# A change to a kernel

A Trainium2 kernel in raw Bass. Each change is traced through the code before it is run; then its result is given, and at the end why.

## The inputs

From the reference program:

~~~python
D_MODEL = 2048
BATCH = 1
SEQ = 256
DEPTH = 1
CTX_LEN = 256
GRID_W = 64
ATTN_HEADS = 8
ATTN_HEAD_DIM = 64
ATTN_VALUE_DIM = 2 * ATTN_HEAD_DIM
ATTN_WIDTH = ATTN_HEADS * ATTN_VALUE_DIM
QK_WIDTH = 2 * ATTN_HEADS * ATTN_HEAD_DIM
ROPE_THETA = 10000.0
Q_BLOCK = 128
POOL_WINDOWS = (2, 4, 8, 16)
POOL_GROUPS = len(POOL_WINDOWS)
POOL_WIDTH = D_MODEL // 2
POOL_GROUP_DIM = POOL_WIDTH // POOL_GROUPS
N_BRANCHES = 2
D_FF = 4 * D_MODEL
EPS = 1e-6
Q_OFF = 0
K_OFF = Q_OFF + QK_WIDTH
V_OFF = K_OFF + QK_WIDTH
P_OFF = V_OFF + ATTN_WIDTH
G_OFF = P_OFF + POOL_WIDTH
IN_WIDTH = G_OFF + N_BRANCHES * D_MODEL
DEPTH_2 = 2
N_MIXERS = 3
HEAD_DIM = 64
ROPE_DIM = HEAD_DIM // 4
ROPE_THETA_2 = 500000.0
NORM_EPS = 1e-5
A_HEADS = D_MODEL // HEAD_DIM
A_KV_HEADS = A_HEADS // 8
A_GROUP = A_HEADS // A_KV_HEADS
A_WIDTH = A_HEADS * HEAD_DIM
A_KV_WIDTH = A_KV_HEADS * HEAD_DIM
A_IN = 2 * A_WIDTH + 2 * A_KV_WIDTH
A_WINDOW = 128
A_QBLOCK = 128
B_HEADS = D_MODEL // HEAD_DIM
def setup_inputs(seed=0):
    out = dict(first_inputs(seed))
    for name, value in second_inputs(seed + 1).items():
        if name != "x":
            out[name + "_2"] = value
    return out
def setup_inputs(seed=0):
    import zlib
    import numpy as np
    out = dict(_drawn_inputs(seed))
    spreads = {}
    factors = {'q_norm_w': 4.414,
     'k_norm_w': 3.638,
     'lambda_q1': 8.0,
     'lambda_q2': 3.935,
     'norm_w_2': 8.0,
     'final_norm_w_2': 2.784,
     'a_sinks_2': 8.0,
     'b_cmp_k_pos_2': 8.0,
     'b_cmp_k_w1_2': 3.632,
     'b_cmp_k_w2_2': 3.637,
     'b_cmp_v_pos_2': 6.603}
    for name, (base, spread) in spreads.items():
        noise = np.random.default_rng([zlib.crc32(name.encode()), seed]).standard_normal(out[name].shape)
        drawn = base * np.exp(spread * noise) if base else spread * noise
        out[name] = __import__('jax').numpy.asarray(drawn.astype(out[name].dtype))
    for name, factor in factors.items():
        out[name] = (out[name] * factor).astype(out[name].dtype)
    return out
~~~

## The kernel

This version passes the check below. Parts that the changes do not touch are left out, as marked.

~~~python
from contextlib import ExitStack
import concourse.bass as bass
import concourse.mybir as mybir
import numpy as np
F32, F32R, I32 = mybir.dt.float32, mybir.dt.float32r, mybir.dt.int32
ACT = mybir.ActivationFunctionType
ALU = mybir.AluOpType
AX = mybir.AxisListType
P = 128
D = 2048
KT = D // P
NW = 512
UK = 4
L = 256
# ... lines 15 to 19 left out
HD = 64
# ... lines 21 to 29 left out
UNIT, GROUP = {}, {}
# ... lines 31 to 37 left out
FRONT_PRODUCTS = [(b, rows) for b, (name, _) in enumerate(FRONT) for rows in range(2 if name in "kv" else 1)]
# ... lines 39 to 75 left out
def plus(base, step, i):
    return base if i is None else base + step * i
def dit_kernel(nc, a, out):
    ctx = ExitStack()
    sb = lambda n, s, d=F32: ctx.enter_context(nc.sbuf_tensor(n, s, d))
    sem = lambda n: ctx.enter_context(nc.semaphore(n))
    v3 = lambda ap, n: ap.rearrange("p (t n) -> p t n", n=n)
    raw = sb("raw", [P, 4, UK, NW])
    whi = sb("whi", [P, 2, UK, NW], F32R)
    wlo = sb("wlo", [P, 2, UK, NW], F32R)
    xhi = sb("xhi", [P, KT, L], F32R)
    xlo = sb("xlo", [P, KT, L], F32R)
# ... lines 88 to 93 left out
    with nc.sbuf_tensor("front2", [P, 12288], F32), nc.sbuf_tensor("chi", [P, 4, L], F32R) as chi, \
            nc.sbuf_tensor("clo", [P, 4, L], F32R) as clo:
        pass
    arena = sb("arena", [P, 16384])
    res, rows, big = arena[:, 0:4096], arena[:, 4096:8192], arena[:, 8192:16384]
# ... lines 99 to 196 left out
    acc = ctx.enter_context(nc.psum_tensor("acc", [P, 4, NW], F32))
    turn = ctx.enter_context(nc.psum_tensor("turn", [P, 2, NW], F32))
    aux = ctx.enter_context(nc.psum_tensor("aux", [P, 2, NW], F32))
# ... lines 200 to 202 left out
    hi_ready, lo_ready = sem("hi_ready"), sem("lo_ready")
    units_used, cond_used, shared_done = sem("units_used"), sem("cond_used"), sem("shared_done")
# ... lines 205 to 243 left out
    def front_destination(p):
        b, rows = FRONT_PRODUCTS[p % 12]
        name, j = FRONT[b]
        return front_out[name, rows][:, :, j * NW:(j + 1) * NW]
    def front_done(eng, p):
        (quarter, n) = divmod(p, 12)
        b, rows = FRONT_PRODUCTS[n]
# ... lines 251 to 253 left out
        else:
            eng.wait_ge(units_used, 2 * (8 * quarter + b) + 2)
# ... lines 256 to 271 left out
    def _(sp):
        count = {"load": 0, "plain": 0, "mod": 0}
        def load(kind, src, narrow=False):
# ... lines 275 to 277 left out
            if n >= 4:
                before = LOADS[0:n - 3]
                if before[-1] == "plain":
                    sp.wait_ge(lo_ready, 2 * before.count("plain"))
# ... lines 282 to 342 left out
        for t, half, through, n in ((0, 0, final_act, 1), (0, 1, final_act, 2), (1, 0, final_dve, 1), (1, 1, final_act, 3)):
            cols = slice(half * W1, (half + 1) * W1)
            sp.wait_ge(through, n)
            sp.dma_start(out[t * P:(t + 1) * P, cols], rows3[:, t, cols]).then_inc(out_sent, 16)
        sp.wait_ge(out_sent, 64)
    @block.gpsimd
    def _(pool):
# ... lines 350 to 374 left out
        def root(n, width, i=None, per=0, first=0):
            pool.wait_ge(mean_ready, plus(n + 1, per, i))
# ... lines 377 to 395 left out
        for n in range(4):
            cols = slice(n * NW, (n + 1) * NW)
            if n:
                pool.wait_ge(units_used, 2 * (UNIT["wo"] + 4 * n - 2))
            pool.dma_start(res3[:, :, cols], a["x"].rearrange("(t p) n -> p t n", p=P)[:, :, cols]).then_inc(x_in[n], 16)
# ... lines 401 to 407 left out
        at = ATTN["a"]
# ... lines 409 to 425 left out
        for g in range(KVG):
            if g:
                pool.wait_ge(round_summed, 2 * g)
            pool.tensor_tensor(v3(v_wide, HD), v_all[:, g * HD:(g + 1) * HD].unsqueeze(1).to_broadcast([HG * NC, HG, HD]),
                               same_head.unsqueeze(2).to_broadcast([HG * NC, HG, HD]), ALU.mult).then_inc(v_wide_ready, 1)
# ... lines 431 to 435 left out
    def _(act):
# ... lines 437 to 439 left out
        def split_halves(first, n, i=None, per=0, loads=0):
            loads = loads or per
            for k, half in ((h // 2, h % 2) for h in range(first, first + n)):
                if k < UNITS:
# ... lines 444 to 446 left out
                    if k >= 2:
                        act.wait_ge(units_used, plus(2 * k - 3 + half, 2 * per, i))
                    on = slice(half * UK // 2, (half + 1) * UK // 2)
                    act.activation(whi[:, k % 2, on], raw[:, n % 4, on], ACT.Copy).then_inc(hi_ready, 1)
        def split(u, n, i=None, per=0, loads=0):
            split_halves(2 * u, 2 * n, i, per, loads)
        def group_done(last, i=None, per=0):
            act.wait_ge(units_used, plus(2 * last + 2, 2 * per, i))
        def banks(g):
            return acc[:, 2 * (g % 2):2 * (g % 2) + 2, :]
        def build(g, k, dst, scale=None, shift=None, i=None, per=0):
            bank = turn[:, g % 2, :]
            act.wait_ge(turned, plus(g + 1, per, i))
            out2 = dst[:, k:k + 2, :].rearrange("p k n -> p (k n)")
            if scale is None:
                act.activation(out2, bank, ACT.Copy).then_inc(hi_rounded, 1)
# ... lines 463 to 491 left out
        def front_build(n):
            quarter, rows, pair = n // 4, n // 2 % 2, n % 2
# ... lines 494 to 499 left out
            if rows:
                act.wait_ge(units_used, 16 * quarter)
            for c in range(2):
                kt = 4 * quarter + 2 * pair + c
# ... lines 504 to 546 left out
        u0, g0 = UNIT["att"], GROUP["att"]
# ... lines 548 to 556 left out
        def round_up(g):
            src = dT[:, 2 * g:2 * g + 2, :] if g < 4 else heads[:, 2 * g - 8:2 * g - 6, :]
            act.wait_ge(units_used, 2 * (UNIT["up"] - 4 + 2 * (g // 4) + 1) + 2)
# ... lines 560 to 563 left out
            act.activation(xhi[:, 2 * g:2 * g + 2, :], src, ACT.Copy).then_inc(up_hi, 1)
        for h in range(HEADS1):
# ... lines 566 to 598 left out
            act.activation(modrow2, acc[:, 2, :], ACT.Copy).then_inc(modrow_ready, 1)
# ... lines 600 to 608 left out
        u0 = UNIT["up"]
# ... lines 610 to 614 left out
        def squares(n, group, junk, tiles=range(T)):
            cols = slice(n * NW, (n + 1) * NW)
# ... lines 617 to 623 left out
        def build_rows(g, t, k, dst):
# ... lines 625 to 627 left out
            for n in range(4):
                on = slice(n * P, (n + 1) * P)
# ... lines 630 to 640 left out
        u0 = 2 * UNIT["mlp"]
# ... lines 642 to 654 left out
        def quarter(e, u0, b0, loads=16):
# ... lines 656 to 695 left out
        def copy_norm(n, at):
            act.wait_ge(norm_turned, n + 1)
            act.activation(at["norm"], aux[:, 1, 0:L], ACT.Copy).then_inc(norm_copied, 1)
        u0 = UNIT["a_in"]
# ... lines 700 to 718 left out
        def attention(name):
# ... lines 720 to 722 left out
            first = 2 * UNIT[at["z"]]
# ... lines 724 to 777 left out
        u0, g0 = UNIT["b_att"], GROUP["b_att"]
        for n in range(4):
# ... lines 780 to 790 left out
            if n < 3:
                scaled(kv6[:, :, n * NW:(n + 1) * NW], banks(g0 + n), ACT.Copy, norm).then_inc(acc_freed, 1)
            else:
                act.activation(gT, banks(g0 + 3)[:, 0, 0:L], ACT.Copy).then_inc(gT_ready, 1)
        def step(kind, n):
# ... lines 796 to 814 left out
            elif kind == "out":
                act.wait_ge(cmp_out, n + 1)
                if n == 0:
                    for c in range(2):
                        on = slice(c * HD, (c + 1) * HD)
# ... lines 820 to 823 left out
        for u in range(16):
            split(u0 + 13 + u + 2, 1)
            if u == 0:
                act.wait_ge(gates_turned, 1)
                scaled(gate_b, v3(banks(g0 + 3)[:, 1, 0:L], P)[:, :, 0:B_GATES], ACT.Sigmoid, norm).then_inc(acc_freed, 1)
            if u in STEPS:
                step(*STEPS[u])
            if u % 4 == 3:
                group_done(u0 + 13 + u)
                scaled(q2[:, :, u // 4 * NW:(u // 4 + 1) * NW], banks(g0 + u // 4), ACT.Copy, norm_q).then_inc(acc_freed, 1)
# ... lines 834 to 846 left out
    def _(dve):
# ... lines 848 to 850 left out
        def split_halves(first, n, i=None, per=0):
            for k, half in ((h // 2, h % 2) for h in range(first, first + n)):
                if k < UNITS:
                    on = slice(half * UK // 2, (half + 1) * UK // 2)
                    dve.wait_ge(hi_ready, plus(2 * k + 1 + half, 2 * per, i))
                    dve.tensor_tensor(wlo[:, k % 2, on], raw[:, LOAD_OF_UNIT[k] % 4, on], whi[:, k % 2, on].bitcast(F32), ALU.subtract)\
                       .then_inc(lo_ready, 1)
        def split(u, n, i=None, per=0):
            split_halves(2 * u, 2 * n, i, per)
        def group_done(last, i=None, per=0):
            dve.wait_ge(units_used, plus(2 * last + 2, 2 * per, i))
        def banks(g):
            return acc[:, 2 * (g % 2):2 * (g % 2) + 2, :]
        def build(g, k, hi, lo, scale=None, shift=False, i=None, per=0):
            dve.wait_ge(hi_rounded, plus(g + 1, per, i))
            bank = turn[:, g % 2, :]
            flat = lambda x: x[:, k:k + 2, :].rearrange("p k n -> p (k n)")
            if shift:
                dve.tensor_tensor(flat(lo), mtmp[:, g % 2, :], flat(hi).bitcast(F32), ALU.subtract).then_inc(xt_ready, 1)
            elif scale is None:
                dve.tensor_tensor(flat(lo), bank, flat(hi).bitcast(F32), ALU.subtract).then_inc(xt_ready, 1)
# ... lines 872 to 876 left out
        def left_operand_of_conditions():
            sc = silu_c[:, :, :].rearrange("p c k -> p k c")
            dve.memset(cflat[:, 2 * KT:], 0.0).then_inc(modw_ready, 1)
# ... lines 880 to 908 left out
        def front_build(n):
            to = 2 * (n % 2) + (0 if n // 2 % 2 else 4 * (n // 4))
            hi, lo = (chi, clo) if n // 2 % 2 else (xhi, xlo)
            dve.wait_ge(hi_rounded, n + 1)
            flat = lambda x: x[:, to:to + 2, :].rearrange("p k n -> p (k n)")
            dve.tensor_tensor(flat(lo), mtmp[:, n % 2, :], flat(hi).bitcast(F32), ALU.subtract).then_inc(xt_ready, 1)
# ... lines 915 to 948 left out
        def mean_squares(h, i):
# ... lines 950 to 952 left out
            dve.tensor_scalar(mean[:, 0:12], mean[:, 0:12], 1.0 / HD, EPS1, ALU.mult, ALU.add).then_inc(mean_ready, 1)
# ... lines 954 to 999 left out
        u0 = UNIT["att"]
        def low_up(g):
            dve.wait_ge(up_hi, g + 1)
            src = dT[:, 2 * g:2 * g + 2, :] if g < 4 else heads[:, 2 * g - 8:2 * g - 6, :]
            dve.tensor_tensor(xlo[:, 2 * g:2 * g + 2, :], src, xhi[:, 2 * g:2 * g + 2, :].bitcast(F32), ALU.subtract).then_inc(up_ready, 1)
        def head(h, i, last=False):
            def probabilities(t):
                dve.wait_ge(scores1, plus(t + 1, T, h))
                link(dve.tensor_reduce(lam[:, 0:2], turn[:, :, :], AX.X, ALU.max), i)
                dve.tensor_scalar(lam[:, 0:2], lam[:, 0:2], -(HD ** -0.5), None, ALU.mult).then_inc(max1, 1)
# ... lines 1010 to 1044 left out
            dve.tensor_copy(modcol[:, bass.ds(h * 8, 8)], acc[:, 3, 0:8]).then_inc(modcol_taken, 1)
# ... lines 1046 to 1066 left out
        def sum_rows(total, c, k, tiles, i=None):
# ... lines 1068 to 1070 left out
            for kk in tiles:
                kt = UK * k + kk
# ... lines 1073 to 1086 left out
        for i in range(4):
            u0 = UNIT["up"] + 4 * i
            cols = slice(i * NW, (i + 1) * NW)
# ... lines 1090 to 1102 left out
            dve.tensor_tensor(rows3[:, :, cols], upa, upb, ALU.add).then_inc(acc_freed, 1)
            split(u0 + 5, 1)
        SUMMED_WITH = {3: 8, 4: 9, 6: 10, 7: 11, 8: 12, 10: 13, 11: 14, 12: 15}
        for n in range(4):
# ... lines 1107 to 1124 left out
            cols = slice(n * NW, (n + 1) * NW)
            if n < 3:
                group_done(u0 + 3)
                link(dve.tensor_tensor(gated_out, banks(n), bc(ga_b[:, cols].unsqueeze(1), [P, T, NW]), ALU.mult))
                dve.wait_ge(x_in[n], 16)
                dve.tensor_tensor(res3[:, :, cols], res3[:, :, cols], gated_out, ALU.add).then_inc(acc_freed, 1)
                split_halves(2 * (u0 + 5) + 1, 1)
        def add_rows(t):
            link(dve.tensor_tensor(gated_out[:, t, :], banks(3)[:, t, :], ga_b[:, cols], ALU.mult))
            if t == 0:
                dve.wait_ge(x_in[3], 16)
            return dve.tensor_tensor(res3[:, t, cols], res3[:, t, cols], gated_out[:, t, :], ALU.add)
        def norm_rows(t, n):
            part = slice(n * NW, (n + 1) * NW)
            dve.wait_ge(rstd_ready, RMS["mlp"] + t + 1)
            dve.tensor_scalar(rows3[:, t, part], res3[:, t, part], rstd[:, t:t + 1], None, ALU.mult).then_inc(normed, 1)
        def build_rows(g, t, k):
            tok = slice(t * P, (t + 1) * P)
            dve.wait_ge(hi_rounded, BUILD["mlp"] + g + 1)
            dve.tensor_tensor(xlo[:, k:k + 4, tok], v3(mtmp[:, g % 2, :], P), xhi[:, k:k + 4, tok].bitcast(F32), ALU.subtract)\
# ... lines 1145 to 1167 left out
        for g in range(4, 8):
            build(BUILD["mlp"] + g, 2 * g, xhi, xlo, shift=True)
# ... lines 1170 to 1173 left out
        def quarter(e, u0, g0, b0, s0, last=False, conditions=False):
# ... lines 1175 to 1179 left out
            def square(n):
                dve.wait_ge(acc_freed, plus(g0 + n + 1, 6, e))
                part = hid[:, :, n * NW:(n + 1) * NW]
                dve.tensor_tensor(part, part, part, ALU.mult).then_inc(squared, 1)
            def hidden(g):
                build(b0 + g, 2 * g, hhi, hlo, i=e, per=4)
# ... lines 1186 to 1188 left out
            if last:
# ... lines 1190 to 1200 left out
            if last:
                add_condition(6)
                add_condition(7)
            for n in range(4):
# ... lines 1205 to 1208 left out
                if last and n:
                    for g in (2 * n - 2, 2 * n - 1):
                        build(BUILD["a"] + g, 2 * g, xhi, xlo, norm_a)
                split(u0 + 11 + 2 * n, 1, e, 16)
                group_done(u0 + 9 + 2 * n, e, 16)
                cols = slice(n * NW, (n + 1) * NW)
                part = yacc[:, :, cols]
# ... lines 1216 to 1218 left out
                if last:
                    dve.wait_ge(modcol_taken, 1 + CONDITIONS1 + 16)
                    dve.wait_ge(acc_freed, g0 + 2 + n + 1)
                    link(dve.tensor_tensor(part, part, bc(gm_b[:, cols].unsqueeze(1), [P, T, NW]), ALU.mult))
                    dve.tensor_tensor(res3[:, :, cols], res3[:, :, cols], part, ALU.add).then_inc(res_done, 1)
            if not last:
                split(u0 + 18, 1, e, 16)
        def norms(n, root):
# ... lines 1227 to 1230 left out
            dve.tensor_scalar(norm_q[:, :], rstd[:, 0:T], HD ** -0.5, None, ALU.mult)
# ... lines 1232 to 1238 left out
        quarter(None, UNIT["mlp"] + 7 * 16, GROUP["mlp"] + 7 * 6, BUILD["hidden"] + 7 * 4, 14, last=True)
        split(UNIT["a_in"] + 2, 1)
        for g in (6, 7):
            build(BUILD["a"] + g, 2 * g, xhi, xlo, norm_a)
# ... lines 1243 to 1256 left out
        def twice(src):
            src = src.rearrange("p t (g d) -> p t g d", g=KVG)
            dve.tensor_copy(kdup[:, :, :, 0:HD], src)
            dve.tensor_copy(kdup[:, :, :, HD:P], src).then_inc(dup_ready, 1)
# ... lines 1261 to 1275 left out
        def attention(name):
# ... lines 1277 to 1279 left out
            first = 2 * UNIT[at["z"]]
            gate3 = v3(at["gate"], L)
            def half_gate(g):
                group_done(UNIT[at["z"]] + 4 * g + 3)
                dve.wait_ge(norm_copied, z0 // KVG + 1)
                dve.tensor_tensor(v3(at["half"][g], L), acc[:, 2:4, :].rearrange("p b (c n) -> p (b c) n", c=2),
                                  bc(at["norm"].unsqueeze(1), [P, 4, L]), ALU.mult).then_inc(acc_freed, 1)
# ... lines 1287 to 1289 left out
            def maxima(q):
# ... lines 1291 to 1298 left out
                for c in range(2):
                    for u in range(2):
                        k = 2 * c + u
                        h = g * HG + 4 * i + 2 * u + c
                        dve.tensor_tensor_reduce(out=prob[:, c, u, :], in0=acc[:, c, u * keys:(u + 1) * keys], in1=at["masks"][t],
# ... lines 1304 to 1332 left out
            def outputs_low(n):
                g, t = divmod(n, T)
                tiles, tok = slice(4 * g, 4 * g + 4), slice(t * P, (t + 1) * P)
                dve.wait_ge(o_hi, r0 + n + 1)
                dve.tensor_tensor(glo[:, tiles, tok], v3(at["o"][n], P), ghi[:, tiles, tok].bitcast(F32), ALU.subtract)                   .then_inc(gated, 1)
# ... lines 1338 to 1358 left out
            split_halves(first + 4, 4)
            for q in range(ns + 4):
# ... lines 1361 to 1380 left out
                if q < ns:
                    split_halves(first + 8 + at["halves"] * q, at["halves"])
                elif q == ns:
                    split_halves(first + 8 + at["halves"] * q, 1)
                if 1 <= q <= ns:
                    copy_probs(q - 1)
                if q == ns:
                    split_halves(first + 9 + at["halves"] * q, 1)
        def add_output(name, n, tiles=slice(0, T)):
# ... lines 1390 to 1393 left out
        for i in range(3, 16):
            split(UNIT["a_out"] + i + 2, 1)
            for g in NEXT_ROWS.get(i, ()):
                build(BUILD["b"] + g, 2 * g, xhi, xlo, norm_b)
# ... lines 1398 to 1401 left out
        for g in (6, 7):
            build(BUILD["b"] + g, 2 * g, xhi, xlo, norm_b)
# ... lines 1404 to 1409 left out
        def step(kind, n):
            if kind == "turn" and n in ("b_kc", "b_vc"):
# ... lines 1412 to 1414 left out
                for half in range(2):
                    on = slice(half * HD, (half + 1) * HD)
                    kc = kcT[on, :].rearrange("p (g c m two) -> p two m g c", g=KVG, c=16, two=2)[:, half]
                    for l in range(2):
                        ins = dve.tensor_tensor(blkT[on, 8 * l:8 * l + 8], kc[:, :, :, l:l + NC],
                                                bc(pos[on, 8 * l:8 * l + 8].unsqueeze(2).unsqueeze(3), [HD, 8, KVG, NC]), ALU.add)
# ... lines 1421 to 1451 left out
        for i in range(3, 16):
            split(UNIT["b_out"] + i + 2, 1)
            if i in OUT_DONE and i < 15:
# ... lines 1455 to 1457 left out
                cols = slice(n * NW, (n + 1) * NW)
                dve.wait_ge(acc_freed, GROUP["b_out"] + n + 1)
                dve.tensor_tensor(rows3[:, :, cols], res3[:, :, cols], bc(fin_w[:, cols].unsqueeze(1), [P, T, NW]), ALU.mult)
        cols = slice(3 * NW, 4 * NW)
        for t in range(T):
            if t == 0:
                dve.wait_ge(first_rows_done, 2)
                add_output("b_out", 3, slice(0, 1)).then_inc(first_rows_added, 1)
                dve.wait_ge(first_rows_added, 2)
            else:
                group_done(UNIT["b_out"] + 15)
                add_output("b_out", 3, slice(1, 2)).then_inc(acc_freed, 1)
                dve.wait_ge(acc_freed, GROUP["b_out"] + 4)
            dve.tensor_tensor(rows3[:, t, cols], res3[:, t, cols], fin_w[:, cols], ALU.mult).then_inc(weighted, 1)
            mean_of_blocks(t, 4 + 10 * T + t - 1, EPS2)
        dve.wait_ge(weighted, 2)
        dve.wait_ge(rstd_ready, RMS["final"] + 2)
        dve.tensor_scalar(rows3[:, 1, 0:W1], rows3[:, 1, 0:W1], rstd[:, 1:2], None, ALU.mult).then_inc(final_dve, 1)
    @block.tensor
    def _(pe):
        for signal, n in ((modcol_ready, 1), (slab_turned, 1)):
            pe.sem_inc(signal, n)
        def multiply(u, k, k_units, bank0, k_first=0, hi=xhi, lo=xlo, i=None, per=0, tiles=range(UK), used=True, tile=lambda kt: kt,
                     rows=range(T)):
            for kk in tiles:
                if kk % 2 == 0:
                    pe.wait_ge(lo_ready, plus(2 * u + 1 + kk // 2, 2 * per, i))
                kt = k_first + UK * k + kk
                w_hi, w_lo = whi[:, u % 2, kk], wlo[:, u % 2, kk]
                for t in rows:
                    bank = acc[:, bank0 + t, :]
                    tok = slice(t * P, (t + 1) * P)
                    pe.matmul(bank, hi[:, tile(kt), tok], w_hi, start=kt == k_first, stop=False, skip_group_check=True)
                    pe.matmul(bank, hi[:, tile(kt), tok], w_lo, start=False, stop=False, skip_group_check=True)
                    mm = pe.matmul(bank, lo[:, tile(kt), tok], w_hi, start=False, stop=kt == k_first + UK * k_units - 1,
                                   skip_group_check=True)
# ... lines 1494 to 1499 stand in the diff
                    if between is not None and (t, k, tiles[0]) == (T - 1, 3, 2):
                        between()
                    mm = multiply(u + k - 2, k, 4, bank0, 0, hi, lo, tiles=tiles, tile=tile, rows=(t,), used=t == T - 1)
                if t == 0:
                    mm.then_inc(first_rows_done, 1)
        def product(u0, g, k_units, k_first=0, hi=xhi, lo=xlo, built=None, i=None, per=0, g_count=0, g_per=0):
            if g_count >= 2:
                pe.wait_ge(acc_freed, plus(g_count - 1, g_per, i))
            for k in range(k_units):
                if built is not None:
                    built(k)
                multiply(u0 + k, k, k_units, 2 * (g % 2), k_first, hi, lo, i, per)
        def condition(c, k, bank, i=None, per=0, loads=0):
            n = LOAD_OF_COND[c]
            pe.wait_ge(raw_in[n % 4], plus(16 * (n // 4 + 1), 4 * loads, i))
            for kk in range(UK):
                kt = UK * k + kk
                mm = pe.matmul(bank[32 * kk:32 * (kk + 1), :], cflat[:, 2 * kt:2 * kt + 32], raw[:, n % 4, kk],
                               start=k == 0, stop=k == 3, tile_position=(0, 32 * kk))
# ... lines 1519 to 1529 left out
        def front_rows(n):
# ... lines 1531 to 1533 left out
            for k in range(2):
                for t in range(T):
                    kt = 4 * quarter + 2 * pair + k
                    mm = pe.transpose(turn[:, n % 2, k * L + t * P:k * L + (t + 1) * P], src[:, t, kt * P:(kt + 1) * P], ident[:, :])
            mm.then_inc(turned, 1)
        def turn_rows(name, src, pairs=range(8), i=None, per=0, ready=None):
            for g in pairs:
                n = (BUILD[name] if name in BUILD else name) + g
                if ready is not None:
                    ready(g)
                if n >= 2:
                    pe.wait_ge(xt_ready, plus(n - 1, per, i))
                for k in range(2):
                    for t in range(T):
                        mm = pe.transpose(turn[:, n % 2, k * L + t * P:k * L + (t + 1) * P],
                                          src[:, t, (2 * g + k) * P:(2 * g + k + 1) * P], ident[:, :])
                mm.then_inc(turned, 1)
        def built(name, i=None, per=0):
            return lambda k: pe.wait_ge(xt_ready, plus(BUILD[name] + 2 * k + 2, per, i))
        def first_group(name, build, src, hi=xhi, lo=xlo, ready=None):
# ... lines 1554 to 1556 left out
            for k in range(4):
                built(build)(k)
                for kk in range(UK):
                    multiply(UNIT[name] + k, k, 4, 2 * (g % 2), 0, hi, lo, tiles=(kk,))
                    if k == 0:
                        turn_rows(build, src, (4 + kk,), ready=ready)
        def turned_groups(name, count, build, src):
            first_group(name, build, src)
            product(UNIT[name] + 4, GROUP[name] + 1, 4, built=built(build), g_count=GROUP[name] + 1)
            groups(name, count // 2 - 1, first=2, build=build)
        def groups(name, turns, first=0, build=None):
            with pe.Fori(0, turns) as i:
                for n in range(2):
                    product(UNIT[name] + 4 * (first + n), GROUP[name] + first + n, 4, built=built(build), i=i, per=8,
                            g_count=GROUP[name] + first + n, g_per=2)
# ... lines 1572 to 1587 left out
        for p, (quarter, (b, rows)) in enumerate((q, x) for q in range(4) for x in FRONT_PRODUCTS):
# ... lines 1589 to 1591 left out
            for part in range(2):
                pe.wait_ge(xt_ready, 4 * quarter + 2 * rows + part + 1)
                hi, lo, k_first = (chi, clo, 0) if rows else (xhi, xlo, 4 * quarter)
                mm = multiply(u, 0, 1, 2 * (p % 2), k_first, hi, lo, tiles=(2 * part, 2 * part + 1), used=rows == shared)
            if shared and rows == 0:
# ... lines 1597 to 1599 left out
            if quarter < 3:
                if (b, rows) == (6, 0):
                    front_rows(4 * (quarter + 1))
                    front_rows(4 * (quarter + 1) + 1)
                if rows == shared:
# ... lines 1605 to 1609 left out
            elif rows == shared and b in (3, 4):
                pe.wait_ge(pool_in, 16)
                pe.wait_ge(acc_freed, 12 * quarter + 2)
                for n in range(2 * (b - 3), 2 * (b - 3) + 2):
# ... lines 1614 to 1617 left out
                    for c in range(2):
                        s = 2 * n + c
                        for t in range(T):
                            mm = pe.matmul(turn[:, n % 2, c * L:(c + 1) * L], u_rows[:, t, s * P:(s + 1) * P], band[:, t, s // 2, :],
# ... lines 1622 to 1624 left out
        u0, g0 = UNIT["att"], GROUP["att"]
# ... lines 1626 to 1632 left out
        def pool_product(g):
# ... lines 1634 to 1636 left out
            for d in range(2):
                for c in range(2):
                    mm = pe.matmul(acc[:, 3, d * L:(d + 1) * L], poolw[:, g, c, d * P:(d + 1) * P], dT[:, 2 * g + c, :],
                                   start=c == 0, stop=c == 1)
            mm.then_inc(y_done, 1)
        for h in range(HEADS1):
            def fill(k):
                if k == 0:
                    pe.wait_ge(acc_freed, g0 + h - (h == 0))
                multiply(u0 + k, k, 4, 0, i=h, per=4)
                if (h, k) == (0, 0):
                    pe.wait_ge(acc_freed, g0)
                condition(COND["att"] + k, k, acc[:, 2, :], h, 4, 8)
            def scores(t):
                pe.wait_ge(exp1, 1 + (plus(t, T, h)))
                for c in range(2):
                    on = slice(c * HD, (c + 1) * HD)
                    mm = pe.matmul(turn[:, c, :], slabT[on, t * P:(t + 1) * P], slabT[on, 256:768], start=True, stop=True)
# ... lines 1655 to 1693 left out
            for s in range(4):
                mm = pe.matmul(acc[:, 3, 2 * s:2 * s + 2], modrow2[:, s * P:(s + 1) * P], sel[:, P:P + 2],
# ... lines 1696 to 1698 left out
        u0, g0 = UNIT["up"], GROUP["up"]
        def sum_rows(b):
# ... lines 1701 to 1704 left out
            total, bank = (gate_sum[b % 2], 1) if b < 4 else (cond_sum[:, (b - 4) * NW:(b - 3) * NW], b % 2)
            pe.matmul(aux[:, bank, :], ones, total, start=True, stop=True).then_inc(modcol_ready, 1)
# ... lines 1707 to 1709 left out
        for i in range(4):
            for k in range(4):
                if k % 2 == 0:
                    pe.wait_ge(acc_freed, g0 + 2 * i + k // 2 - 1)
                if i == 0:
                    pe.wait_ge(up_ready, 2 * k + 2)
                multiply(u0 + 4 * i + k, k % 2, 2, 2 * (k // 2), 8 * (k // 2))
# ... lines 1717 to 1722 left out
        u0, g0 = UNIT["wo"], GROUP["wo"]
        for n in range(4):
            pe.wait_ge(acc_freed, g0 + n - 1)
            for k in range(4 if n < 3 else 2):
                if n == 0:
                    built("mix")(k)
                multiply(u0 + 4 * n + k, k, 4, 2 * ((g0 + n) % 2), 0, ghi, glo, tile=mix_tile)
# ... lines 1730 to 1739 left out
        last_units(u0 + 14, 2 * ((g0 + 3) % 2), ghi, glo, mix_tile, between=lambda: turn_tiles(0, 0, 0))
        u0, g0 = UNIT["mlp"], GROUP["mlp"]
        def first_columns():
            def part(t, k, tiles):
                multiply(u0 + k, k, 4, 2 * (g0 % 2), tiles=tiles, rows=(t,), used=t == 1)
# ... lines 1745 to 1747 left out
            pe.wait_ge(acc_freed, g0 - 1)
            pe.wait_ge(xt_ready, BUILD["mlp"] + 1)
            part(0, 0, range(UK))
# ... lines 1751 to 1761 left out
            for k in (2, 3):
                built("mlp")(k)
                for n in range(2):
                    multiply(u0 + k, k, 4, 2 * (g0 % 2), tiles=(2 * n, 2 * n + 1))
                    if (k, n) == (2, 0):
                        turn_pair(7)
        def quarter(e, u0, g0, b0, s0, first=False, last=False):
            def hidden(pairs):
                turn_rows(b0, hid, pairs, i=e, per=4,
                          ready=lambda g: pe.wait_ge(squared, plus(s0 + g // 2 + 1, 2, e)))
            if first:
                first_columns()
            else:
                product(u0, 0, 4, built=built("mlp"), i=e, per=16, g_count=g0, g_per=6)
            pe.wait_ge(acc_freed, plus(g0, 6, e))
            for k in range(4):
                multiply(u0 + 4 + k, k, 4, 2, i=e, per=16)
                if last and k in (0, 3):
# ... lines 1780 to 1783 left out
            pe.wait_ge(acc_freed, plus(g0 + 1, 6, e))
            pe.wait_ge(xt_ready, plus(b0 + 2, 4, e))
            for tiles in ((0, 1, 2), (3,)):
                multiply(u0 + 8, 0, 2, 0, 0, hhi, hlo, e, 16, tiles=tiles)
# ... lines 1788 to 1790 left out
            multiply(u0 + 9, 1, 2, 0, 0, hhi, hlo, e, 16)
            for n in range(1, 4):
                pe.wait_ge(acc_freed, plus(g0 + 1 + n, 6, e))
                for k in range(2):
                    for tiles in ((0, 1), (2, 3)):
                        multiply(u0 + 8 + 2 * n + k, k, 2, 2 * (n % 2), 0, hhi, hlo, e, 16, tiles=tiles)
                        if last and k == 1 and tiles[0] == 0:
                            turn_rows("a", res3, (2 * n - 2, 2 * n - 1), ready=lambda g: pe.wait_ge(res_done, g // 2 + 1))
        quarter(None, u0, g0, BUILD["hidden"], 0, first=True)
        with pe.Fori(1, 7) as e:
            quarter(e, u0, g0, BUILD["hidden"], 0)
        quarter(None, u0 + 7 * 16, g0 + 7 * 6, BUILD["hidden"] + 7 * 4, 14, last=True)
# ... lines 1803 to 1814 left out
            pe.wait_ge(norm_set, n + 1)
            for t in range(T):
                mm = pe.matmul(aux[:, 1, t * P:(t + 1) * P], at["norm_w"][:, t, :], ident[:, :], start=True, stop=True)
            mm.then_inc(norm_turned, 1)
        u0, g0 = UNIT["a_in"], GROUP["a_in"]
        for g in range(5):
            pe.wait_ge(acc_freed, g0 + g - 1)
            for k in range(4):
                if g == 0:
                    built("a")(k)
                multiply(u0 + 4 * g + k, k, 4, 2 * (g % 2))
                if g == 0 and k == 0:
                    turn_rows("a", res3, (6, 7), ready=lambda g: pe.wait_ge(res_done, 4))
                if g == 1 and k == 2:
                    turn_keys("a_k", 1)
                    turn_norm(0, ATTN["a"])
                if g >= 2 and k == 2:
                    turn_queries("a", g - 2)
        def multiply_gate(u, k, tiles):
            for kk in tiles:
                if kk % 2 == 0:
                    pe.wait_ge(lo_ready, 2 * u + 1 + kk // 2)
                kt = UK * k + kk
                for c in range(4):
                    bank = acc[:, 2 + c // 2, c % 2 * L:(c % 2 + 1) * L]
                    cols = slice(c * P, (c + 1) * P)
                    pe.matmul(bank, whi[:, u % 2, kk, cols], xhi[:, kt, :], start=kt == 0 and c % 2 == 0, stop=False,
                              skip_group_check=True)
                    pe.matmul(bank, wlo[:, u % 2, kk, cols], xhi[:, kt, :], start=False, stop=False, skip_group_check=True)
                    mm = pe.matmul(bank, whi[:, u % 2, kk, cols], xlo[:, kt, :], start=False, stop=kt == KT - 1,
                                   skip_group_check=True)
                if kk % 2 == 1:
                    mm.then_inc(units_used, 1)
        def multiply_out(name, i, tiles=range(UK)):
            n, k = OUT_ORDER[i]
            multiply(UNIT[name] + i, k, 4, 2 * ((GROUP[name] + n) % 2), 0, ghi, glo, tiles=tiles)
        def attention(name):
            at = ATTN[name]
            slots, s0, r0, z0 = at["slots"], at["slot0"], at["round0"], at["group0"]
            ns = ROUNDS * slots
            def fill(half):
                u, part = divmod(half, 2)
                tiles = (0, 1) if part == 0 else (2, 3)
                if u < 16:
                    if u % 4 == 0 and part == 0:
                        pe.wait_ge(acc_freed, GROUP[at["z"]] + u // 4 - (u == 0))
                    multiply_gate(UNIT[at["z"]] + u, u % 4, tiles)
                else:
                    if u == 16 and part == 0:
                        pe.wait_ge(acc_freed, GROUP[at["out"]])
                    pe.wait_ge(gated, r0 + 2 * (u - 16) + 2)
                    multiply_out(at["out"], u - 16, tiles)
            def scores(q):
# ... lines 1868 to 1874 left out
                for u in range(2):
                    j = 2 * i + u if name == "a" else i
                    for c in range(2):
                        on = slice(c * HD, (c + 1) * HD)
                        mm = pe.matmul(acc[:, c, u * keys:(u + 1) * keys], at["qT"][on, g, t, j, :],
                                       at["kT"][u][on, g * L:g * L + keys], start=True, stop=True)
# ... lines 1881 to 1893 left out
            def outputs(q):
# ... lines 1895 to 1903 left out
                for k in range(t + 1):
                    for u in range(2 if name == "b" else 1):
# ... lines 1906 to 1909 left out
                        for c in range(2):
                            mm = pe.matmul(aux[c * HD:(c + 1) * HD, n % 2, to:to + w], at["v"](g, u, k),
                                           pT[:, 512 * c + o:512 * c + o + w], start=i == k == u == 0, stop=k == t,
                                           tile_position=(0, c * HD), skip_group_check=True)
                mm.then_inc(summed, 1)
            def compressed(n):
                bank = aux[:, (n + 1) % 2, :]
                if n >= 0:
                    pe.wait_ge(cmp_weighed, n + 1)
                    pe.wait_ge(taken, r0 + n)
                    mm = pe.transpose(bank[0:HG * NC, P:2 * P], cmp_p[n % 2], ident[:, :])
                if n + 1 < ROUNDS:
                    g, t = divmod(n + 1, T)
                    for j in range(4):
                        mm = pe.matmul(bank[:, 2 * NC * j:2 * NC * (j + 1)], at["qT"][:, g, t, j, :],
                                       kc_pair[:, g].rearrange("p c n -> p (c n)"), start=True, stop=True)
                mm.then_inc(cmp_scored, 1)
            def compressed_outputs(n):
                pe.wait_ge(cmp_pT_ready, n + 1)
                pe.wait_ge(v_wide_ready, n // T + 1)
                for j in range(4):
                    mm = pe.matmul(aux[:, n % 2, j * P:(j + 1) * P], v_wide[:, j * P:(j + 1) * P], cmp_pT, start=False, stop=True,
                                   skip_group_check=True)
# ... lines 1933 to 1975 left out
        through = lambda g: pe.wait_ge(acc_freed, GROUP["a_out"] + g // 2 + 1)
# ... lines 1977 to 1980 left out
        u0, g1 = UNIT["b_att"], GROUP["b_att"]
        for n in range(3):
            pe.wait_ge(acc_freed, g1 + n - 1)
            for k in range(4):
                if n == 0:
                    built("b")(k)
                multiply(u0 + 4 * n + k, k, 4, 2 * ((g1 + n) % 2))
                if n == 0 and k == 0:
                    turn_rows("b", res3, (6, 7), ready=through)
        g0 = g1
        pe.wait_ge(acc_freed, g0 + 2)
        gates_bank = 2 * ((g0 + 3) % 2)
        u = u0 + 12
        for kt in range(KT):
            if kt % 8 == 0:
                pe.wait_ge(lo_ready, 2 * u + 1 + kt // 8)
            cols = slice(kt % 4 * P, (kt % 4 + 1) * P)
            for n, (w, x) in enumerate(((whi, xhi), (wlo, xhi), (whi, xlo))):
                mm = pe.matmul(acc[:, gates_bank, 0:L], w[:, u % 2, kt // 4, cols], x[:, kt, :], start=kt == 0 and n == 0,
                               stop=kt == KT - 1 and n == 2, skip_group_check=True)
            if kt % 8 == 7:
                mm.then_inc(units_used, 1)
        def step(kind, n):
# ... lines 2004 to 2020 left out
                    mm = pe.transpose(aux[:, 1, k * 60:(k + 1) * 60], hz[:, k * P:(k + 1) * P], ident[0:60, 0:60])
                mm.then_inc(hT_turned, 1)
            elif kind == "out":
                pe.wait_ge(hT_ready, n + 1)
                if n == 0:
                    for c in range(2):
                        for k in range(2):
                            mm = pe.matmul(aux[c * HD:(c + 1) * HD, 0, 0:60], w2c[:, 0, k, :], hT[:, k, :], start=k == 0, stop=k == 1,
                                           tile_position=(0, c * HD))
                else:
                    for g in range(KVG):
                        for k in range(2):
                            mm = pe.matmul(aux[0:HG * NC, 0, g * HD:(g + 1) * HD],
                                           hT_wide[:, k, g * HG * NC:(g + 1) * HG * NC], w2c[:, 1, k, :],
                                           start=k == 0, stop=k == 1)
                mm.then_inc(cmp_out, 1)
        pe.wait_ge(xt_ready, BUILD["b"] + 8)
        pe.wait_ge(zeroed, 3)
# ... lines 2039 to 2045 stand in the diff
                    mm = pe.transpose(acc[:, gates_bank + 1, t * P:(t + 1) * P], gT[:, t * P:(t + 1) * P], ident[:, :])
                mm.then_inc(gates_turned, 1)
            if u in STEPS:
                step(*STEPS[u])
        attention("b")
        for i in range(3, 14):
            output("b_out", i)
        last_units(UNIT["b_out"] + 14, 2 * ((GROUP["b_out"] + 3) % 2), ghi, glo)
    ctx.close()
def shape_constants():
    f = np.float32
    sel = np.zeros((P, P + 2), f)
    sel[0::32, 0:P] = 1
    for c in range(2):
        sel[c::32, P + c] = 1
    band = np.zeros((L, 4, L), f)
    for g, w in enumerate((2, 4, 8, 16)):
        for t in range(L):
            lo, hi = max(t - w // 2, 0), min(t + w - w // 2, L)
            band[lo:hi, g, t] = 1.0 / (hi - lo)
            band[t, g, t] -= 1
    band = band.reshape(T, P, 4, L).transpose(1, 0, 2, 3)
    half = HD // 2
    inv = (f(10000.0) ** (-np.arange(0, half, 2, dtype=f) / f(half))).astype(f)
    tok = np.arange(L)
    cos, sin = np.ones((6, P, HD), f), np.zeros((6, P, HD), f)
    for n, pos in enumerate((tok // 64, tok % 64)):
        ang = pos.astype(f)[:, None] * inv[None, :]
        c, s = np.cos(ang).reshape(T, P, 16), np.sin(ang).reshape(T, P, 16)
        for tiles in (slice(0, 2), slice(2, 4)):
# ... lines 2076 to 2080 left out
    k1, k2 = np.arange(P), np.arange(L)
# ... lines 2082 to 2101 left out
def kernel(**inputs):
# ... lines 2103 to 2114 left out
    out = nc.dram_tensor("out_y", (L, D), F32, kind="ExternalOutput").ap()
    dit_kernel(nc, aps, out)
    r = run_bass_kernel_spmd(nc, [{f"in_{n}": x for n, x in arrays.items()}], core_ids=[0])
    return r.results[0]["out_y"].reshape(1, L, D)
~~~

## The check

Each version is built for the chip and then run in the instruction-level simulator with its race detector on. The run must end, and the outputs must be finite and agree with the reference within bounds. A version can fail by a data race, a semaphore race, a deadlock, NaN or inf, wrong values, a read of memory that it has not written, or a refusal by the build. The simulator fills memory that was never written with NaN and refuses most reads of bytes that still belong to an earlier tile.

## Change 1, to the kernel above

~~~diff
--- before.py
+++ after.py
@@ -1494,6 +1494,22 @@
                 if kk % 2 == 1 and used:
                     mm.then_inc(units_used, 1)
             return mm
+        def multiply_halves(u, k, k_units, bank0):
+            for kk in range(UK):
+                if kk % 2 == 0:
+                    pe.wait_ge(lo_ready, 2 * u + 1 + kk // 2)
+                kt = UK * k + kk
+                first, last = kt == 0, kt == UK * k_units - 1
+                for x, w in ((xhi, whi), (xhi, wlo), (xlo, whi)):
+                    for turn_of in range(2):
+                        for c in range(2):
+                            on, t = slice(c * HD, (c + 1) * HD), (c + turn_of) % 2
+                            mm = pe.matmul(acc[:, bank0 + t, :], x[on, kt, t * P:(t + 1) * P], w[on, u % 2, kk],
+                                           start=first and turn_of == 0 and x is xhi and w is whi,
+                                           stop=last and turn_of == 1 and x is xlo, skip_group_check=True,
+                                           tile_position=(c * HD, 0))
+                if kk % 2 == 1:
+                    mm.then_inc(units_used, 1)
         def last_units(u, bank0, hi, lo, tile=lambda kt: kt, between=None):
             for t in range(T):
                 for k, tiles in ((2, (0, 1, 2, 3)), (3, (0, 1)), (3, (2, 3))):
@@ -2039,7 +2055,7 @@
         for u in range(16):
             if u % 4 == 0:
                 pe.wait_ge(acc_freed, g0 + 4 + u // 4 - 1)
-            multiply(u0 + 13 + u, u % 4, 4, 2 * ((g0 + u // 4) % 2))
+            multiply_halves(u0 + 13 + u, u % 4, 4, 2 * ((g0 + u // 4) % 2))
             if u == 0:
                 pe.wait_ge(gT_ready, 1)
                 for t in range(T):
~~~

### Trace

**Step 1. The hunks.**
- Hunk 1 adds `multiply_halves(u, k, k_units, bank0)`. It reads `xhi`, `xlo`, `whi`, `wlo` as 64-partition slices, writes `acc[:, bank0 + t, :]`, waits on `lo_ready` and increments `units_used`. It also passes `tile_position=(c * HD, 0)`.
- Hunk 2 replaces `multiply(u0 + 13 + u, ...)` by `multiply_halves(...)` in the 16-unit loop after `pe.wait_ge(zeroed, 3)`. The arguments and the bank choice are the same. No tensor or semaphore is added.

**Step 2. Do the semaphore counts stay the same?**
`multiply` waits `lo_ready >= 2 * u + 1 + kk // 2` at kk = 0 and 2. The new code has the same wait with `i` None. For unit U = u0 + 13 the values are 2U + 1 and 2U + 2, and for the last unit, U + 15, they are 2U + 31 and 2U + 32.
`mm.then_inc(units_used, 1)` fires at kk = 1 and kk = 3, two per unit, as `multiply` does with `used=True`.
ScalarE's `split_halves` waits `units_used >= 2 * k - 3 + half` and `group_done` waits `2 * last + 2`, so those totals are still met.
The increment sits on the last matmul of the pair. The Trainium skill's tensor engine page says MATMULs start and end in program order and that one increment on the last tile's MATMUL is sound. The counts close here.

**Step 3. Are the operands written and legal?**
`x[on, kt, t * P:(t + 1) * P]` is [64, 128] at start partition 0 or 64. `w[on, u % 2, kk]` is [64, 512] at the same start partition. The output is 128 partitions from 0 by 512 fp32, one whole bank.
`tile_position=(c * HD, 0)` gives (0, 0) and (64, 0), which match the operands' start partitions and the output's start.
`xhi` and `xlo` are covered by `pe.wait_ge(xt_ready, BUILD["b"] + 8)`, and `wlo`, and `whi` through `hi_ready`, by the `lo_ready` wait. All names are in scope. How the builder treats F32R in a 64-row tile is not printed, and nothing here shows a refusal.

**Step 4. Is the arithmetic complete, and are the start flags right?**
At u = 0, kk = 0, kt = 0, the first pair is (xhi, whi).
- turn_of = 0, c = 0: t = 0, rows 0–63, bank0, start=True.
- turn_of = 0, c = 1: t = 1, rows 64–127, bank0 + 1, start=True.
- turn_of = 1, c = 0: t = 1, rows 0–63, bank0 + 1, start=False.
- turn_of = 1, c = 1: t = 0, rows 64–127, bank0, start=False.

Each bank is started once and gets both halves of the contraction. The pairs (xhi, wlo) and (xlo, whi) do the same with start=False.
In a middle trip, u = 6, kk = 1, kt is 9 and no start or stop is set. At u = 3, kk = 3, kt is 15, and stop falls on turn_of = 1 of the `xlo` pair, the last write of each bank. In order, the sums equal the old ones up to rounding.

**Step 5. Are the banks free of other engines?**
`pe.wait_ge(acc_freed, g0 + 4 + u // 4 - 1)` stands before each group, and `bank0` is 0 or 2 by `(g0 + u // 4) % 2`. The gate transposes go to `gates_bank + 1`, with `gates_bank = 2 * ((g0 + 3) % 2)`, which is the other pair from u = 0's banks. These lines are unchanged, and `group_done` still orders ScalarE's reads after the group's last increment.

**Step 6. Do matmuls of different row tiles meet in one bank?**
Rows 0–63 and rows 64–127 are two row tiles, A (c = 0) and B (c = 1). The issue order for one (x, w) pair, with bank0 = 0, is:
1. A to bank 0
2. B to bank 1
3. A to bank 1
4. B to bank 0

The next pair begins with A to bank 0.

Matmuls 1 and 2 write different banks, which is the purpose of `(c + turn_of) % 2`. The question is about 2 and 3. The Trainium skill's tensor engine page says tiles in distinct row groups run concurrently, starting about 4 ns apart. Matmul 3 needs only rows 0–63, so it can follow matmul 1 while matmul 2, which began later on rows 64–127, is still writing bank 1. All stream 512 columns, so matmul 2 ends after matmul 1, and the ends of 2 and the start of 3 can overlap in bank 1.
The seam repeats. Matmul 4 (B, bank 0) is followed directly by the next pair's matmul 1 (A, bank 0). Here the two writes are adjacent in issue order with different row tiles and one bank.

**Step 7. Does any line order them?**
Between matmuls 2 and 3 there is no wait, and between two pairs there is none either. The only waits in the new code are `lo_ready` at even kk, which concern VectorE's split and not the completion of these matmuls. `units_used` is incremented but PE does not wait on it.
Could in-order start and end close this? It orders which write begins first and ends first. It does not keep the streams apart, and the same page shows concurrent spans under that rule.
The Trainium skill's PSUM page says different row tiles may not access one bank at the same time and that software must synchronize them. It reports a PSUM collision error at four or more fp32 columns per matmul. These write 512, over all quadrants. Nothing in the code meets that requirement.

**Step 8. How do other row-tiled places in the kernel compare?**
In `scores(t)` the row slice `on` picks `turn[:, c, :]`, and in attention scores it picks `acc[:, c, ...]`. There each row tile keeps its own bank within the group. The new code swaps them, so the earlier form does not cover it.

**Step 9. Weighing.**
Waits, counts, operands and start flags hold, and the sums would agree if the matmuls ran one at a time. What remains is the pair of row tiles writing one bank with nothing between them, first met at u = 0, kk = 0, matmuls 2 and 3, and repeated through 16 units. The forecast is a reported race, a PSUM bank conflict between row tiles. The remaining doubt is whether the detector treats two TensorE writes on one queue as ordered.

Verdict before the run: it fails with a data race (chance of passing: 23 in 100).

### Result

The version failed with a data race.

~~~text
PsumBankConflict: PSUM bank conflict (core 0): PE WRITE(acc) and the earlier PE WRITE(acc) both use PSUM bank 3, partitions 0-31, and nothing orders them: the earlier instruction is PE instruction #8886 and engine PE is only synchronized with PE instructions through #8836. PSUM collision: two Tensor Engine matmuls from different row tiles (stationary operands at SBUF partitions 64 and 0, tiling mode 64x128) write the same PSUM bank quadrant (partitions 0-127 and 0-127) without ordering. The PE array runs different row tiles of one tiling mode concurrently; on trn2 this is NRT error 1004 (PSUM_COLLISION) at 4 or more fp32 columns per matmul and silently wrong sums at 1-2 columns.
Prior Instruction I-15326 :  PE Matmult out=[dt.float32@acc_set+1536:[[2048, 128], [1, 512]]] in=[dt.float32r@whi_set+264192:[[4096, 64], [1, 512]], dt.float32r@xhi_set+262272:[[4096, 64], [1, 128]]] start_tensor_calc=True stop_tensor_calc=False tile_size=(64, 128) tile_position=(64, 0) 
Current Instruction I-15327 :  PE Matmult out=[dt.float32@acc_set+1536:[[2048, 128], [1, 512]]] in=[dt.float32r@whi_set+2048:[[4096, 64], [1, 512]], dt.float32r@xhi_set+128:[[4096, 64], [1, 128]]] start_tensor_calc=False stop_tensor_calc=False tile_size=(64, 128) tile_position=(0, 0) 
~~~

## Trying a fix

Step 6 found this: its matmuls 2 and 3 are I-15326 (PE #8886) and I-15327, from stationary operands at partitions 64 and 0, both writing `acc_set+1536`, bank 3. PE is synchronized only through #8836. Each exchange of banks needs a PE wait on completion.

~~~diff
--- before.py
+++ after.py
@@ -202,4 +202,5 @@
     raw_in = [sem(f"raw_in{i}") for i in range(4)]
     hi_ready, lo_ready = sem("hi_ready"), sem("lo_ready")
+    row_tiles_done = sem("row_tiles_done")
     units_used, cond_used, shared_done = sem("units_used"), sem("cond_used"), sem("shared_done")
     acc_freed = sem("acc_freed")
@@ -1496,19 +1497,20 @@
             return mm
         def multiply_halves(u, k, k_units, bank0):
-            for kk in range(UK):
-                if kk % 2 == 0:
-                    pe.wait_ge(lo_ready, 2 * u + 1 + kk // 2)
-                kt = UK * k + kk
-                first, last = kt == 0, kt == UK * k_units - 1
-                for x, w in ((xhi, whi), (xhi, wlo), (xlo, whi)):
-                    for turn_of in range(2):
-                        for c in range(2):
-                            on, t = slice(c * HD, (c + 1) * HD), (c + turn_of) % 2
-                            mm = pe.matmul(acc[:, bank0 + t, :], x[on, kt, t * P:(t + 1) * P], w[on, u % 2, kk],
-                                           start=first and turn_of == 0 and x is xhi and w is whi,
-                                           stop=last and turn_of == 1 and x is xlo, skip_group_check=True,
-                                           tile_position=(c * HD, 0))
-                if kk % 2 == 1:
-                    mm.then_inc(units_used, 1)
+            for part in range(2):
+                pe.wait_ge(lo_ready, 2 * u + 1 + part)
+                for turn_of in (part, 1 - part):
+                    if turn_of != part:
+                        pe.wait_ge(row_tiles_done, 2 * (u - UNIT["b_att"] - 13) + part + 1)
+                    for kk in (2 * part, 2 * part + 1):
+                        kt = UK * k + kk
+                        first, last = kt == 0, kt == UK * k_units - 1
+                        for x, w in ((xhi, whi), (xhi, wlo), (xlo, whi)):
+                            for c in range(2):
+                                on, t = slice(c * HD, (c + 1) * HD), (c + turn_of) % 2
+                                mm = pe.matmul(acc[:, bank0 + t, :], x[on, kt, t * P:(t + 1) * P], w[on, u % 2, kk],
+                                               start=first and turn_of == 0 and x is xhi and w is whi,
+                                               stop=last and turn_of == 0 and x is xlo, skip_group_check=True,
+                                               tile_position=(c * HD, 0))
+                    mm.then_inc(row_tiles_done if turn_of == part else units_used, 1)
         def last_units(u, bank0, hi, lo, tile=lambda kt: kt, between=None):
             for t in range(T):
~~~

Each half unit exchanges banks once, behind a PE wait on the last matmul before the exchange. The orders (0, 1) and (1, 0) join without an exchange at half and unit seams. Counts on `row_tiles_done` run from 1 to 32; `units_used` keeps two per unit. Start falls on each bank's first write, stop on its last. The risks are the semaphore total, the changed summation order, and a later conflict with row tiles in left-out attention lines. Chance of passing: 84 in 100.

The patched version passed the check.

The run confirms that one PE wait on `row_tiles_done` at each exchange closes the reported conflict; the patched version was not run on a chip. The patch cures the fault and keeps the 64-row pairs on different banks. It gives up the overlap of matmuls across each of the 32 exchanges. The reversed order in the second half of a unit also removes the exchange at the seams, which no run tested alone.

## Why change 1 failed

The deciding rule is in the message and on the Trainium skill's PSUM page: different row tiles of one tiling mode may not write one bank quadrant at once, and software must order them. Before the change, `multiply` passed operands that span 128 partitions, so these units used a single row tile and queue order was enough. The hazard is real on the chip: that page measured error 1004 at four or more columns, and each matmul here writes 512.

The trace in hindsight. Steps 6 and 7 decided it, and both hold. Step 6 took bank0 = 0 as an example; the reported pair has bank0 = 2, which leaves the same order. The result settles step 9's doubt, since the checker does not count two TensorE writes from different row tiles of one tiling mode to the same bank quadrant as ordered by their queue. It also settles step 3's doubt about F32R in a 64-row tile, because these instructions were built and issued. The seam between matmul 4 and the next pair's matmul 1 does not appear in the message. The patched version keeps one assignment of banks to row tiles across that seam and waits where the assignment changes.

To carry over. When matmuls use different row tiles, list the PSUM bank and quadrants of each matmul in issue order and check that a wait on completion or an explicit drain stands between any two of one tiling mode from different row tiles that write the same quadrant of one bank, neighbours or not. Alternating banks within a pair does not help where the alternation turns round.
